# A change to a kernel

A Trainium2 kernel in Tile. Each change is traced through the code before it is run; then its result is given, and at the end why.

## The inputs

From the reference program:

~~~python
D_MODEL = 1024
BATCH = 1
SEQ = 256
DEPTH = 2
N_MIXERS = 4
GROUP_W = D_MODEL // N_MIXERS
HEAD_DIM = 64
N_HEADS = GROUP_W // HEAD_DIM
D_FF = 2816
FFN_RESID = 0.5
SC_WIDTH = 3
CHUNK = 128
CM_WIDTH = 31
RANK_W = 32
RANK_A = 32
RANK_G = 64
A_COLS = 3 * GROUP_W
B_COLS = 2 * GROUP_W
C_COLS = 3 * GROUP_W + RANK_W + RANK_A + RANK_G
D_COLS = 2 * GROUP_W
IN_COLS = A_COLS + B_COLS + C_COLS + D_COLS
RMS_EPS = 1e-6
LN_EPS = 1e-5
GN_EPS = 1e-5 * HEAD_DIM
kernel_name = "hybrid_headgroup_conv_gmlp_rwkv7_conformer"
_first_inputs = setup_inputs
_narrow_inputs = setup_inputs
~~~

The reference program's inputs, by name, type and shape:

~~~text
x: float32 [1, 256, 1024]
ffn1_pre_g: float32 [2, 1024]
ffn1_w_gate: float32 [2, 1024, 2816]
ffn1_w_up: float32 [2, 1024, 2816]
ffn1_w_down: float32 [2, 2816, 1024]
ffn1_post_g: float32 [2, 1024]
mix_pre_g: float32 [2, 1024]
w_in: float32 [2, 1024, 2688]
sc_conv_w: float32 [2, 3, 256]
sg_ln_w: float32 [2, 256]
sg_ln_b: float32 [2, 256]
sg_w: float32 [2, 4, 128, 128]
sg_b: float32 [2, 4, 128]
rk_mu: float32 [2, 896]
rk_w0: float32 [2, 256]
rk_w_up: float32 [2, 32, 256]
rk_a0: float32 [2, 256]
rk_a_up: float32 [2, 32, 256]
rk_g_up: float32 [2, 64, 256]
rk_k_k: float32 [2, 256]
rk_k_a: float32 [2, 256]
rk_r_k: float32 [2, 4, 64]
rk_ln_w: float32 [2, 256]
rk_ln_b: float32 [2, 256]
cm_conv_w: float32 [2, 31, 256]
cm_conv_b: float32 [2, 256]
cm_ln_w: float32 [2, 256]
cm_ln_b: float32 [2, 256]
w_out: float32 [2, 1024, 1024]
mix_post_g: float32 [2, 1024]
ffn2_pre_g: float32 [2, 1024]
ffn2_w_gate: float32 [2, 1024, 2816]
ffn2_w_up: float32 [2, 1024, 2816]
ffn2_w_down: float32 [2, 2816, 1024]
ffn2_post_g: float32 [2, 1024]
~~~

## The kernel

This version passes the check below.

~~~python
import math
from contextlib import ExitStack
import concourse.bass as bass
import concourse.tile as tile
from concourse import bass_utils, mybir
from concourse.masks import make_identity
from concourse._compat import with_exitstack
F32 = mybir.dt.float32
F32R = mybir.dt.float32r
U8 = mybir.dt.uint8
AF = mybir.ActivationFunctionType
ALU = mybir.AluOpType
P = 128
L = 2
D = 1024
F = 2816
NB = 2
KT = D // P
NG = F // 256
RMS_EPS = 1e-6
LN_EPS = 1e-5
GN_EPS = 64e-5
Q = 0.5 * math.exp(-0.5)
GROUPS = [("rk", 512), ("vl", 384), ("z", 512), ("ca", 512), ("gb", 256), ("uv", 512)]
COLS = {}
_n = 0
for _name, _w in (("g1", 8), ("gm", 8), ("g2", 8), ("sc", 6), ("cm", 62), ("cmb", 2), ("cmw", 2), ("cml", 2),
                  ("mu", 7), ("w0", 2), ("a0", 2), ("kk", 2), ("ka", 2), ("rk", 2), ("lnw", 2), ("lnb", 2),
                  ("sgb", 4)):
    COLS[_name] = (_n, _n + _w)
    _n += _w
NCOLS = _n
NM = 9
C1 = 12
C2 = 4
F1 = 8
F2 = 4
@with_exitstack
def trunk_kernel(ctx: ExitStack, tc: tile.TileContext, a, out):
    nc = tc.nc
    const = ctx.enter_context(tc.tile_pool(name="const", bufs=1))
    wp = ctx.enter_context(tc.tile_pool(name="wp", bufs=14))
    rawp = ctx.enter_context(tc.tile_pool(name="rawp", bufs=4))
    act = ctx.enter_context(tc.tile_pool(name="act", bufs=1))
    work = ctx.enter_context(tc.tile_pool(name="work", bufs=2))
    ps = ctx.enter_context(tc.tile_pool(name="ps", bufs=2, space=bass.MemoryType.PSUM))
    def acc_bank(name):
        return ps.tile([P, 512], F32, name=name, tag="acc", bufs=4)
    def mm_bank(name):
        return ps.tile([P, 512], F32, name=name, tag="mm", bufs=2)
    def tp_bank(name):
        return ps.tile([P, 512], F32, name=name, tag="tp", bufs=2)
    x = [act.tile([P, D], F32, name=f"x{b}") for b in range(NB)]
    nc.sync.dma_start(x[0], a["x"][0:P, :])
    ident = const.tile([P, P], F32, name="ident")
    make_identity(nc, ident)
    par = const.tile([P, L, NCOLS], F32, name="par")
    nc.scalar.dma_start(par, a["par"])
    masks = const.tile([P, NM, P], U8, name="masks")
    for m0, m1 in ((0, 8), (8, NM)):
        mraw = rawp.tile([P, 8, P], mybir.dt.int32, name="mraw", tag="raw")
        nc.scalar.dma_start(mraw[:, 0:m1 - m0, :], a["masks"][:, m0:m1, :])
        nc.vector.tensor_copy(masks[:, m0:m1, :], mraw[:, 0:m1 - m0, :])
    hind = const.tile([P, 8], F32, name="hind")
    nc.scalar.dma_start(hind, a["hind"])
    bones = const.tile([P, P], F32, name="bones")
    nc.scalar.dma_start(bones, a["bones"])
    nc.scalar.dma_start(x[1], a["x"][P:2 * P, :])
    ones = const.tile([P, P], F32, name="ones")
    nc.gpsimd.memset(ones, 1.0)
    mhalf = const.tile([P, 4], F32, name="mhalf")
    nc.gpsimd.memset(mhalf, -0.5)
    dpar = const.tile([P, L, 8], F32, name="dpar")
    for l in range(L):
        c0 = COLS["w0"][0]
        nc.gpsimd.tensor_scalar(out=dpar[:, l, 0:4], in0=par[:, l, c0:c0 + 4], scalar1=0.5, scalar2=0.0,
                                op0=ALU.mult, op1=ALU.add)
        c0 = COLS["ka"][0]
        nc.gpsimd.tensor_scalar(out=dpar[:, l, 4:6], in0=par[:, l, c0:c0 + 2], scalar1=0.5, scalar2=0.0,
                                op0=ALU.mult, op1=ALU.add)
        nc.gpsimd.tensor_scalar(out=dpar[:, l, 6:8], in0=par[:, l, c0:c0 + 2], scalar1=-0.5, scalar2=0.0,
                                op0=ALU.mult, op1=ALU.add)
    def col(l, name, j=0, n=1):
        c0 = COLS[name][0] + j
        return par[:, l, c0:c0 + n]
    wcount = [0]
    W2 = {2, 4, 7, 9, 11}
    def split(src, c0, n, shared):
        raw = rawp.tile([P, 1024], F32, name="raw", tag="raw")
        nc.sync.dma_start(raw[:, 0:n], src[:, c0:c0 + n])
        tag = "w"
        nb = 14
        if shared:
            if wcount[0] % 12 in W2:
                tag, nb = "w2", 10
            wcount[0] += 1
        hi = wp.tile([P, 1024], F32R, name="whi", tag=tag, bufs=nb)
        lo = wp.tile([P, 1024], F32R, name="wlo", tag=tag, bufs=nb)
        nc.scalar.copy(hi[:, 0:n], raw[:, 0:n])
        nc.vector.tensor_tensor(out=lo[:, 0:n], in0=raw[:, 0:n], in1=hi.bitcast(F32)[:, 0:n], op=ALU.subtract)
        return hi, lo
    def mm3(dst, sh, sl, hi, lo, c0, n, start, stop):
        nc.tensor.matmul(dst, lhsT=sh, rhs=hi[:, c0:c0 + n], start=start, stop=False)
        nc.tensor.matmul(dst, lhsT=sh, rhs=lo[:, c0:c0 + n], start=False, stop=False)
        nc.tensor.matmul(dst, lhsT=sl, rhs=hi[:, c0:c0 + n], start=False, stop=stop)
    def rsqrt(src, n, mul, eps, name):
        r = work.tile([P, 4], F32, name=name, tag=name, bufs=4)
        nc.gpsimd.tensor_scalar(out=r[:, 0:n], in0=src, scalar1=mul, scalar2=eps, op0=ALU.mult, op1=ALU.add)
        nc.gpsimd.tensor_tensor(out=r[:, 0:n], in0=r[:, 0:n], in1=mhalf[:, 0:n], op=ALU.pow)
        return r
    def prenorm(l, b, gname):
        xh = act.tile([P, KT, P], F32R, name=f"xh{b}")
        xl = act.tile([P, KT, P], F32R, name=f"xl{b}")
        g = col(l, gname, 0, 8)
        for h in range(2):
            tp = tp_bank("xT")
            for k in range(4):
                kk = 4 * h + k
                nc.tensor.transpose(tp[:, k * P:(k + 1) * P], x[b][:, kk * P:(kk + 1) * P], ident)
            xg = work.tile([P, 4, P], F32, name="xg", tag="f2", bufs=F2)
            nc.vector.tensor_tensor(out=xg, in0=tp.rearrange("p (k t) -> p k t", k=4),
                                    in1=g[:, 4 * h:4 * h + 4].unsqueeze(2).broadcast_to([P, 4, P]), op=ALU.mult)
            sl = slice(4 * h, 4 * h + 4)
            nc.scalar.copy(xh[:, sl, :], xg)
            nc.vector.tensor_tensor(out=xl[:, sl, :], in0=xg, in1=xh.bitcast(F32)[:, sl, :], op=ALU.subtract)
        sqs = work.tile([P, 512], F32, name="sqs", tag="f2", bufs=F2)
        ss = work.tile([P, 2], F32, name="ss", tag="ss", bufs=4)
        for h in range(2):
            nc.scalar.activation(out=sqs, in_=x[b][:, 512 * h:512 * h + 512], func=AF.Square, scale=1.0 / 32,
                                 accum_out=ss[:, h:h + 1])
        s1 = work.tile([P, 1], F32, name="s1", tag="s1", bufs=4)
        nc.gpsimd.tensor_tensor(out=s1, in0=ss[:, 0:1], in1=ss[:, 1:2], op=ALU.add)
        r = rsqrt(s1, 1, 1.0, RMS_EPS, "rpre")
        return xh, xl, r[:, 0:1]
    def postnorm(b, banks, gp, half):
        sqs = work.tile([P, 512], F32, name="sqs", tag="f2", bufs=F2)
        ss = work.tile([P, 2], F32, name="ss", tag="ss", bufs=4)
        for h in range(2):
            nc.scalar.activation(out=sqs, in_=banks[h], func=AF.Square, scale=1.0 / 32, accum_out=ss[:, h:h + 1])
        s1 = work.tile([P, 1], F32, name="s1", tag="s1", bufs=4)
        nc.gpsimd.tensor_tensor(out=s1, in0=ss[:, 0:1], in1=ss[:, 1:2], op=ALU.add)
        m = 4.0 if half else 1.0
        r = rsqrt(s1, 1, m, m * RMS_EPS, "rpost")
        for h in range(2):
            t = work.tile([P, 512], F32, name="pt", tag="f2", bufs=F2)
            hs = slice(512 * h, 512 * h + 512)
            nc.vector.scalar_tensor_tensor(out=t, in0=banks[h], scalar=r[:, 0:1], in1=gp[:, hs],
                                           op0=ALU.mult, op1=ALU.mult)
            nc.vector.tensor_tensor(out=x[b][:, hs], in0=x[b][:, hs], in1=t, op=ALU.add)
    def load_gp(idx):
        gp = act.tile([P, D], F32, name="gp")
        nc.scalar.dma_start(gp, a["post_g"][idx:idx + 1, :].broadcast_to([P, D]))
        return gp
    def ffn(l, f, nxt, first):
        src = a["ffn"][l, f]
        gp = load_gp(3 * l + 2 * f)
        X = nxt["X"]
        gu, dn = {}, {}
        hT, hs = {}, {}
        accs = [None, None]
        def prep_gu(i):
            gu[i] = []
            for u in range(2):
                raw = src[3 * i + u]
                gu[i] += [split(raw, 0, 1024, True), split(raw, 1024, 1024, True)]
        def prep_dn(i):
            raw = src[3 * i + 2]
            dn[i] = [split(raw, 0, 1024, True), split(raw, 1024, 1024, True)]
        def GU(b, i):
            xh, xl, r = X[b]
            pg = mm_bank("pgu")
            for k in range(KT):
                hi, lo = gu[i][k // 2]
                mm3(pg, xh[:, k, :], xl[:, k, :], hi, lo, (k % 2) * 512, 512, k == 0, k == KT - 1)
            s = work.tile([P, 256], F32, name="silu", tag="f1", bufs=F1)
            nc.scalar.activation(out=s, in_=pg[:, 0:256], func=AF.Silu, scale=r)
            h = work.tile([P, 256], F32, name="h", tag="f1", bufs=F1)
            nc.vector.scalar_tensor_tensor(out=h, in0=pg[:, 256:512], scalar=r, in1=s, op0=ALU.mult, op1=ALU.mult)
            hs[b, i] = h
        def TR(b, i):
            h = hs.pop((b, i))
            tp = tp_bank("hTp")
            for j in range(2):
                nc.tensor.transpose(tp[:, j * P:(j + 1) * P], h[:, j * P:(j + 1) * P], ident)
            hh = work.tile([P, 256], F32R, name="hh", tag="f1", bufs=F1)
            hl = work.tile([P, 256], F32R, name="hl", tag="f1", bufs=F1)
            nc.scalar.copy(hh, tp[:, 0:256])
            nc.vector.tensor_tensor(out=hl, in0=tp[:, 0:256], in1=hh.bitcast(F32), op=ALU.subtract)
            hT[b, i] = (hh, hl)
        def DN(b, i):
            if accs[b] is None:
                accs[b] = [acc_bank(f"dn{b}_{h}") for h in range(2)]
            hh, hl = hT.pop((b, i))
            for j in range(2):
                hi, lo = dn[i][j]
                first = i == 0 and j == 0
                last = i == NG - 1 and j == 1
                js = slice(j * P, (j + 1) * P)
                for h in range(2):
                    mm3(accs[b][h], hh[:, js], hl[:, js], hi, lo, 512 * h, 512, first, last)
        def finish(b):
            postnorm(b, accs[b], gp, True)
            nxt["start"](b)
        prep_gu(0)
        GU(0, 0)
        if first:
            GU(1, 0)
            TR(0, 0)
            TR(1, 0)
        prep_gu(1)
        GU(0, 1)
        if not first:
            TR(0, 0)
        prep_dn(0)
        DN(0, 0)
        TR(0, 1)
        if not first:
            GU(1, 0)
        GU(1, 1)
        if not first:
            TR(1, 0)
        DN(1, 0)
        TR(1, 1)
        for i in range(2, NG):
            prep_gu(i)
            GU(0, i)
            prep_dn(i - 1)
            DN(0, i - 1)
            TR(0, i)
            GU(1, i)
            if i == NG - 1:
                prep_dn(i)
                DN(0, i)
            DN(1, i - 1)
            TR(1, i)
        finish(0)
        DN(1, NG - 1)
        finish(1)
    def mix(l, nxt):
        gp = load_gp(3 * l + 1)
        X = nxt["X"]
        lora = act.tile([P, 768], F32, name="lora")
        nc.scalar.dma_start(lora, a["lora"][l])
        sgw = act.tile([P, 4, P], F32, name="sgw")
        nc.scalar.dma_start(sgw, a["sgw"][l])
        sgln = act.tile([P, 512], F32, name="sgln")
        nc.scalar.dma_start(sgln, a["sgln"][l:l + 1, :].broadcast_to([P, 512]))
        nc.gpsimd.affine_select(out=sgw, in_=sgw, pattern=[[0, 4], [1, P]], compare_op=ALU.is_ge,
                                fill=0.0, base=0, channel_multiplier=-1)
        def zero_tile(shape, name):
            t = wp.tile(shape, F32, name=name, tag="w2", bufs=10)
            nc.gpsimd.memset(t, 0.0)
            return t
        PB = [zero_tile([P, 4, 2, P], f"PB{b}") for b in range(NB)]
        PK = [zero_tile([P, 4, 2, P], f"PK{b}") for b in range(NB)]
        XX = [zero_tile([P, 2, 4, P], f"XX{b}") for b in range(NB)]
        yh = [wp.tile([P, 8, P], F32R, name=f"yh{b}", tag="w2", bufs=10) for b in range(NB)]
        yl = [wp.tile([P, 8, P], F32R, name=f"yl{b}", tag="w2", bufs=10) for b in range(NB)]
        for t in yh + yl:
            nc.gpsimd.memset(t.bitcast(F32)[:, 0, 0:1], 0.0)
        def emit_y(b, m, src, from_psum=False):
            sl = slice(2 * m, 2 * m + 2)
            nc.scalar.copy(yh[b][:, sl, :], src)
            nc.vector.tensor_tensor(out=yl[b][:, sl, :], in0=src, in1=yh[b].bitcast(F32)[:, sl, :], op=ALU.subtract)
        W = {}
        def prep(g):
            n = GROUPS[g][1]
            ps_ = []
            kper = 4 if n > 256 else 8
            for u in range(KT // kper):
                raw = a["win_" + GROUPS[g][0]][l, u]
                for s in range(2):
                    ps_.append(split(raw, s * kper // 2 * n, kper // 2 * n, False))
            W[g] = (ps_, kper // 2)
        def proj(g, b):
            n = GROUPS[g][1]
            xh, xl, r = X[b]
            pairs, kp = W[g]
            pg = mm_bank("pin")
            for k in range(KT):
                hi, lo = pairs[k // kp]
                mm3(pg[:, 0:n], xh[:, k, :], xl[:, k, :], hi, lo, (k % kp) * n, n, k == 0, k == KT - 1)
            return pg
        def t256(name):
            return work.tile([P, 256], F32, name=name, tag="f1", bufs=F1)
        def c256(name):
            return work.tile([P, 256], F32, name=name, tag="c1", bufs=C1)
        pc = [act.tile([P, 11, P + 1], F32, name=f"pc{b}") for b in range(NB)]
        nc.gpsimd.memset(pc[0][:, 0:7, 0:1], 0.0)
        R = [dict() for _ in range(NB)]
        def c_in(b):
            r = X[b][2]
            for g, n, j0, nj in ((0, 512, 0, 4), (1, 384, 4, 3)):
                pg = proj(g, b)
                ptok = work.tile([P, 512], F32, name="ptok", tag="f2", bufs=F2)
                nc.scalar.activation(out=ptok[:, 0:n], in_=pg[:, 0:n], func=AF.Copy, scale=r)
                tp = tp_bank("pcT")
                for j in range(nj):
                    nc.tensor.transpose(tp[:, j * P:(j + 1) * P], ptok[:, j * P:(j + 1) * P], ident)
                nc.scalar.copy(pc[b][:, j0:j0 + nj, 1:P + 1], tp[:, 0:nj * P].rearrange("p (j t) -> p j t", j=nj))
            if b == 0:
                nc.gpsimd.tensor_copy(pc[1][:, 0:7, 0:1], pc[0][:, 0:7, P:P + 1])
        def c_prep(b):
            S = R[b]
            pcb = pc[b]
            for j0, nj in ((4, 3), (0, 4)):
                diff = work.tile([P, nj, P], F32, name="diff", tag="c2", bufs=C2)
                nc.vector.tensor_tensor(out=diff, in0=pcb[:, j0:j0 + nj, 0:P], in1=pcb[:, j0:j0 + nj, 1:P + 1],
                                        op=ALU.subtract)
                for j in range(j0 + nj - 1, j0 - 1, -1):
                    nc.vector.scalar_tensor_tensor(out=pcb[:, j, 1:P + 1], in0=diff[:, j - j0, :],
                                                   scalar=col(l, "mu", j), in1=pcb[:, j, 1:P + 1],
                                                   op0=ALU.mult, op1=ALU.add)
            rT, kT, vT = pcb[:, 0:2, 1:P + 1], pcb[:, 2:4, 1:P + 1], pcb[:, 4:6, 1:P + 1]
            S["vT"] = vT
            lt = work.tile([P, P], F32, name="lt", tag="c1", bufs=C1)
            nc.scalar.activation(out=lt[0:32, :], in_=pcb[0:32, 6, 1:P + 1], func=AF.Tanh)
            nc.scalar.copy(lt[32:64, :], pcb[32:64, 6, 1:P + 1])
            nc.scalar.activation(out=lt[64:P, :], in_=pcb[64:P, 6, 1:P + 1], func=AF.Tanh, scale=0.5)
            nc.vector.tensor_scalar(out=lt[64:P, :], in0=lt[64:P, :], scalar1=0.5, scalar2=0.5,
                                    op0=ALU.mult, op1=ALU.add)
            wa = acc_bank("wa")
            gb_ = acc_bank("gx")
            for q in range(6):
                dst = wa[:, q * P:(q + 1) * P] if q < 4 else gb_[:, (q - 4) * P:(q - 3) * P]
                nc.tensor.matmul(dst, lhsT=lora[:, q * P:(q + 1) * P], rhs=lt, start=True, stop=True)
            th = work.tile([P, 4, P], F32, name="th", tag="c2", bufs=C2)
            for j in range(4):
                nc.scalar.activation(out=th[:, j, :], in_=wa[:, j * P:(j + 1) * P], func=AF.Tanh, scale=0.5,
                                     bias=dpar[:, l, j:j + 1])
            c = work.tile([P, 2, P + 1], F32, name="c", tag="c1", bufs=C1)
            nc.gpsimd.memset(c[:, :, 0:1], 0.0)
            for j in range(2):
                nc.vector.tensor_tensor_scan(out=c[:, j, 1:P + 1], data0=th[:, j, :], data1=ones, initial=0.0,
                                             op0=ALU.add, op1=ALU.add)
            cb = work.tile([P, 4], F32, name="cb", tag="cb")
            nc.vector.tensor_scalar(out=cb[:, 0:2], in0=c[:, :, 64], scalar1=Q, scalar2=None, op0=ALU.mult)
            nc.vector.tensor_scalar(out=cb[:, 2:4], in0=c[:, :, 64], scalar1=-Q, scalar2=None, op0=ALU.mult)
            ep = work.tile([P, 2, P + 1], F32, name="ep", tag="c1", bufs=C1)
            em = work.tile([P, 2, P + 1], F32, name="em", tag="c1", bufs=C1)
            for j in range(2):
                nc.scalar.activation(out=em[:, j, :], in_=c[:, j, :], func=AF.Exp, scale=Q, bias=cb[:, 2 + j:3 + j])
            for j in range(2):
                nc.scalar.activation(out=ep[:, j, :], in_=c[:, j, :], func=AF.Exp, scale=-Q, bias=cb[:, j:j + 1])
            edge = work.tile([P, 2], F32, name="edge", tag="edge")
            nc.vector.tensor_copy(edge, ep[:, :, P] if b == 0 else em[:, :, 0])
            S["edge"] = edge
            AT, BT = pcb[:, 7:9, 1:P + 1], pcb[:, 9:11, 1:P + 1]
            kk = work.tile([P, 2, P], F32, name="kk", tag="c1", bufs=C1)
            for j in range(2):
                nc.scalar.activation(out=kk[:, j, :], in_=kT[:, j, :], func=AF.Copy, scale=col(l, "kk", j))
            sq = work.tile([P, 2, P], F32, name="sq", tag="c1", bufs=C1)
            nc.scalar.activation(out=sq, in_=kk, func=AF.Square)
            for j in range(2):
                nc.tensor.matmul(gb_[:, 256:260], lhsT=sq[:, j, :], rhs=hind[:, 4 * j:4 * j + 4],
                                 start=j == 0, stop=j == 1)
            inv = work.tile([P, 4], F32, name="inv", tag="inv")
            nc.vector.tensor_scalar(out=inv, in0=gb_[:, 256:260], scalar1=1e-24, scalar2=None, op0=ALU.max)
            nc.vector.reciprocal(out=inv, in_=inv)
            inv64 = c256("inv64")
            nc.vector.tensor_copy(inv64.rearrange("p (h d) -> p h d", h=4),
                                  inv.unsqueeze(2).broadcast_to([P, 4, 64]))
            invT = acc_bank("invT")
            for j in range(2):
                nc.tensor.transpose(invT[:, j * P:(j + 1) * P], inv64[:, j * P:(j + 1) * P], ident)
            gT = work.tile([P, 2, P], F32, name="gT", tag="c1", bufs=C1)
            nc.scalar.copy(gT, gb_[:, 0:256].rearrange("p (j t) -> p j t", j=2))
            S["gT"] = gT
            nc.vector.scalar_tensor_tensor(out=BT, in0=th[:, 2:4, :], scalar=1.0, in1=kk, op0=ALU.add, op1=ALU.mult)
            nc.vector.scalar_tensor_tensor(out=BT, in0=BT, scalar=0.5, in1=em[:, :, 1:P + 1],
                                           op0=ALU.mult, op1=ALU.mult)
            nc.vector.tensor_tensor(out=kk, in0=kk, in1=ep[:, :, 0:P], op=ALU.mult)
            nc.vector.scalar_tensor_tensor(out=AT, in0=kk, scalar=-1.0,
                                           in1=invT[:, 0:256].rearrange("p (j t) -> p j t", j=2),
                                           op0=ALU.mult, op1=ALU.mult)
            k2 = work.tile([P, 2, P], F32, name="k2", tag="c1", bufs=C1)
            for j in range(2):
                nc.scalar.activation(out=k2[:, j, :], in_=th[:, 2 + j, :], func=AF.Identity,
                                     scale=dpar[:, l, 4 + j:5 + j], bias=dpar[:, l, 6 + j:7 + j])
            nc.vector.scalar_tensor_tensor(out=k2, in0=k2, scalar=1.0, in1=kT, op0=ALU.add, op1=ALU.mult)
            rkk = work.tile([P, 2, P], F32, name="rkk", tag="c1", bufs=C1)
            for j in range(2):
                nc.vector.scalar_tensor_tensor(out=rkk[:, j, :], in0=rT[:, j, :], scalar=col(l, "rk", j),
                                               in1=k2[:, j, :], op0=ALU.mult, op1=ALU.mult)
            nc.vector.tensor_tensor(out=rT, in0=rT, in1=ep[:, :, 1:P + 1], op=ALU.mult)
            nc.vector.tensor_tensor(out=kT, in0=k2, in1=em[:, :, 1:P + 1], op=ALU.mult)
            S["A"], S["R"], S["B"], S["K"] = AT, rT, BT, kT
            S["AR"] = [pcb[:, j:j + 8:7, 1:P + 1] for j in range(2)]
            tp = acc_bank("vtp")
            for j in range(2):
                nc.tensor.transpose(tp[:, j * P:(j + 1) * P], vT[:, j, :], ident)
            nc.tensor.matmul(tp[:, 256:512], lhsT=bones, rhs=rkk.rearrange("p j t -> p (j t)"),
                             start=True, stop=True)
            vt = c256("vt")
            nc.scalar.copy(vt, tp[:, 0:256])
            S["vt"] = vt
            nc.vector.tensor_tensor(out=vT, in0=tp[:, 256:512].rearrange("p (j t) -> p j t", j=2), in1=vT,
                                    op=ALU.mult)
            if b == 0:
                tb = acc_bank("btp")
                for j in range(2):
                    for i in range(2):
                        q = 2 * j + i
                        nc.tensor.transpose(tb[:, q * P:(q + 1) * P], (BT, kT)[i][:, j, :], ident)
                bt = work.tile([P, 4, P], F32, name="bt", tag="c2", bufs=C2)
                nc.scalar.copy(bt, tb.rearrange("p (q t) -> p q t", q=4))
                S["bt"] = bt
        def hp(h):
            return slice(64 * (h % 2), 64 * (h % 2) + 64)
        mP = masks[:, 0:2, :].unsqueeze(1).broadcast_to([P, 2, 2, P])
        def mL(i):
            return masks[:, 2 + i:3 + i, :].broadcast_to([P, 4, P])
        def c_pair(b):
            S = R[b]
            BK, AR = (S["B"], S["K"]), S["AR"]
            for i, dst in ((0, PB[b]), (1, PK[b])):
                pp = [acc_bank("pp0"), acc_bank("pp1")]
                for j in range(2):
                    for e in range(2):
                        nc.tensor.matmul(pp[e][:, j * 256:(j + 1) * 256], lhsT=BK[i][hp(e), j, :],
                                         rhs=AR[j][hp(e)], start=True, stop=True)
                dv = dst.rearrange("p (j e) i t -> p j e i t", e=2)
                for e in range(2):
                    nc.vector.copy_predicated(out=dv[:, :, e], mask=mP,
                                              data=pp[e].rearrange("p (h i t) -> p h i t", h=2, i=2))
        def c_lvl0(b):
            S = R[b]
            Xm, XT = XX[b][:, 0], XX[b][:, 1]
            S["Xm"], S["XT"] = Xm, XT
            lps = acc_bank("lps")
            for h in range(4):
                nc.tensor.transpose(lps[:, h * P:(h + 1) * P], PB[b][:, h, 1, :], ident)
            nc.gpsimd.tensor_copy(Xm, ident.unsqueeze(1).broadcast_to([P, 4, P]))
            nc.vector.copy_predicated(out=Xm, mask=mL(0), data=lps.rearrange("p (h t) -> p h t", h=4))
            tx(b)
        def tx(b):
            S = R[b]
            tp = acc_bank("xtp")
            for h in range(4):
                nc.tensor.transpose(tp[:, h * P:(h + 1) * P], S["Xm"][:, h, :], ident)
            nc.scalar.copy(S["XT"], tp.rearrange("p (h t) -> p h t", h=4))
        def c_z(b):
            S = R[b]
            zp = acc_bank("zp")
            for h in range(4):
                nc.tensor.matmul(zp[:, h * P:(h + 1) * P], lhsT=PB[b][:, h, 1, :], rhs=S["Xm"][:, h, :],
                                 start=True, stop=True)
            z = work.tile([P, 4, P], F32, name="zz", tag="c2", bufs=C2)
            nc.scalar.copy(z, zp.rearrange("p (h t) -> p h t", h=4))
            S["z"] = z
        def c_w(b, i):
            S = R[b]
            w = acc_bank("wps")
            last = i == 6
            for h in range(4):
                if last:
                    nc.tensor.matmul(w[:, h * P:(h + 1) * P], lhsT=S["z"][:, h, :], rhs=S["XT"][:, h, :],
                                     start=True, stop=True)
                else:
                    nc.tensor.matmul(w[:, h * P:(h + 1) * P], lhsT=S["XT"][:, h, :], rhs=S["z"][:, h, :],
                                     start=True, stop=True)
            nc.vector.copy_predicated(out=S["XT"] if last else S["Xm"], mask=mL(i),
                                      data=w.rearrange("p (h t) -> p h t", h=4))
            if not last:
                tx(b)
        def half(ap512, e):
            return ap512.rearrange("p (j e f d) -> p j e f d", j=2, e=2, f=2)[:, :, e, e, :]
        def c_u(b, S0):
            S = R[b]
            vt = S["vt"]
            xp = acc_bank("x0")
            for h in range(4):
                j = h // 2
                reg = xp[:, h * P:(h + 1) * P]
                nc.tensor.matmul(reg, lhsT=PK[b][:, h, 1, :], rhs=vt[:, j * P:(j + 1) * P], start=True,
                                 stop=S0 is None)
                if S0 is not None:
                    nc.tensor.matmul(reg, lhsT=S["A"][:, j, :], rhs=S0[:, j, :], start=False, stop=True)
            x0 = c256("x0s")
            x0v = x0.rearrange("p (j e d) -> p j e d", j=2, e=2)
            for e in range(2):
                nc.scalar.copy(x0v[:, :, e, :], half(xp, e))
            up = acc_bank("u")
            for h in range(4):
                j = h // 2
                nc.tensor.matmul(up[:, h * P:(h + 1) * P], lhsT=S["XT"][:, h, :], rhs=x0[:, j * P:(j + 1) * P],
                                 start=True, stop=True)
            u = c256("us")
            uv = u.rearrange("p (j e d) -> p j e d", j=2, e=2)
            for e in range(2):
                nc.scalar.copy(uv[:, :, e, :], half(up, e))
            S["u"] = u
        def c_state():
            S = R[0]
            sp = acc_bank("sp")
            for j in range(2):
                js = slice(j * P, (j + 1) * P)
                nc.tensor.matmul(sp[:, js], lhsT=S["bt"][:, 2 * j, :], rhs=S["u"][:, js], start=True, stop=False)
                nc.tensor.matmul(sp[:, js], lhsT=S["bt"][:, 2 * j + 1, :], rhs=S["vt"][:, js], start=False, stop=True)
            S0 = work.tile([P, 2, P], F32, name="S0", tag="c1", bufs=C1)
            nc.gpsimd.memset(S0, 0.0)
            for h in range(4):
                j, cs = h // 2, slice(64 * (h % 2), 64 * (h % 2) + 64)
                nc.vector.tensor_scalar(out=S0[hp(h), j, cs], in0=sp[hp(h), h // 2 * P + cs.start:h // 2 * P + cs.stop],
                                        scalar1=S["edge"][hp(h), j:j + 1], scalar2=R[1]["edge"][hp(h), j:j + 1],
                                        op0=ALU.mult, op1=ALU.mult)
            return S0
        def c_y(b, S0):
            S = R[b]
            vt = S["vt"]
            yp = acc_bank("yp")
            for h in range(4):
                j = h // 2
                js = slice(j * P, (j + 1) * P)
                reg = yp[:, h * P:(h + 1) * P]
                nc.tensor.matmul(reg, lhsT=PK[b][:, h, 0, :], rhs=vt[:, js], start=True, stop=False)
                if S0 is not None:
                    nc.tensor.matmul(reg, lhsT=S["R"][:, j, :], rhs=S0[:, j, :], start=False, stop=False)
                nc.tensor.matmul(reg, lhsT=PB[b][:, h, 0, :], rhs=S["u"][:, js], start=False, stop=True)
            st = work.tile([P, 4, 6], F32, name="st", tag="st")
            mv = work.tile([P, 4, 2], F32, name="mv", tag="mv")
            def reg64(h):
                c0 = h * P + 64 * (h % 2)
                return yp[:, c0:c0 + 64]
            for h in range(4):
                nc.vector.bn_stats(out=st[:, h, :], in_=reg64(h))
            for h in range(4):
                nc.vector.bn_aggr(out=mv[:, h, :], in_=st[:, h, :])
            rs = rsqrt(mv[:, :, 1], 4, 1.0, GN_EPS, "rgn")
            yn = c256("yn")
            for h in range(4):
                nc.vector.tensor_scalar(out=yn[:, 64 * h:64 * h + 64], in0=reg64(h), scalar1=mv[:, h, 0:1],
                                        scalar2=rs[:, h:h + 1], op0=ALU.subtract, op1=ALU.mult)
            tp = acc_bank("ynT")
            for j in range(2):
                nc.tensor.transpose(tp[:, j * P:(j + 1) * P], yn[:, j * P:(j + 1) * P], ident)
            o = work.tile([P, 2, P], F32, name="oc", tag="c1", bufs=C1)
            for j in range(2):
                nc.scalar.activation(out=o[:, j, :], in_=tp[:, j * P:(j + 1) * P], func=AF.Identity,
                                     scale=col(l, "lnw", j), bias=col(l, "lnb", j))
            nc.vector.tensor_tensor(out=o, in0=o, in1=S["vT"], op=ALU.add)
            nc.vector.tensor_tensor(out=o, in0=o, in1=S["gT"], op=ALU.mult)
            emit_y(b, 2, o)
        zT = act.tile([P, 2, 256 + 30], F32, name="zT")
        nc.gpsimd.memset(zT[:, :, 0:30], 0.0)
        ca_T = act.tile([P, 2, 256 + 2], F32, name="caT")
        nc.gpsimd.memset(ca_T[:, :, 0:2], 0.0)
        def ln_stats(src, eps, name):
            st = work.tile([P, 6], F32, name="st1", tag="st1")
            mv = work.tile([P, 2], F32, name=name + "mv", tag=name + "mv")
            nc.vector.bn_stats(out=st, in_=src)
            nc.vector.bn_aggr(out=mv, in_=st)
            return mv, rsqrt(mv[:, 1:2], 1, 1.0, eps, name)
        def d_in(b):
            pg = proj(2, b)
            r = X[b][2]
            rh = work.tile([P, 1], F32, name="rh", tag="rh")
            nc.gpsimd.tensor_scalar(out=rh, in0=r, scalar1=0.5, scalar2=0.0, op0=ALU.mult, op1=ALU.add)
            tz = t256("tk")
            nc.scalar.activation(out=tz, in_=pg[:, 256:512], func=AF.Tanh, scale=rh)
            nc.vector.tensor_scalar(out=tz, in0=tz, scalar1=0.5, scalar2=0.5, op0=ALU.mult, op1=ALU.add)
            z = t256("tk")
            nc.vector.scalar_tensor_tensor(out=z, in0=pg[:, 0:256], scalar=r, in1=tz, op0=ALU.mult, op1=ALU.mult)
            tp = tp_bank("zTp")
            for j in range(2):
                nc.tensor.transpose(tp[:, j * P:(j + 1) * P], z[:, j * P:(j + 1) * P], ident)
            nc.scalar.copy(zT[:, :, 30 + P * b:30 + P * b + P], tp[:, 0:256].rearrange("p (j t) -> p j t", j=2))
        def d_conv():
            zc = act.tile([P, 2, 256], F32, name="zc")
            for j in range(2):
                nc.scalar.activation(out=zc[:, j, :], in_=zT[:, j, 0:256], func=AF.Identity,
                                     scale=col(l, "cm", 31 * j), bias=col(l, "cmb", j))
            for k in range(1, 31):
                for j in range(2):
                    nc.vector.scalar_tensor_tensor(out=zc[:, j, :], in0=zT[:, j, k:k + 256],
                                                   scalar=col(l, "cm", 31 * j + k), in1=zc[:, j, :],
                                                   op0=ALU.mult, op1=ALU.add)
            return zc
        def d_out(b, zc):
            tp = tp_bank("zcT")
            for j in range(2):
                nc.tensor.transpose(tp[:, j * P:(j + 1) * P], zc[:, j, b * P:(b + 1) * P], ident)
            mv, rs = ln_stats(tp[:, 0:256], LN_EPS, "dln")
            zn = t256("tk")
            nc.vector.tensor_scalar(out=zn, in0=tp[:, 0:256], scalar1=mv[:, 0:1], scalar2=rs[:, 0:1],
                                    op0=ALU.subtract, op1=ALU.mult)
            t2 = tp_bank("znT")
            for j in range(2):
                nc.tensor.transpose(t2[:, j * P:(j + 1) * P], zn[:, j * P:(j + 1) * P], ident)
            yd = work.tile([P, 2, P], F32, name="yd", tag="f1", bufs=F1)
            for j in range(2):
                nc.scalar.activation(out=yd[:, j, :], in_=t2[:, j * P:(j + 1) * P], func=AF.Silu,
                                     scale=col(l, "cmw", j), bias=col(l, "cml", j))
            emit_y(b, 3, yd)
        def a_in(b):
            r = X[b][2]
            pg = proj(3, b)
            gc = t256("tk")
            nc.scalar.activation(out=gc, in_=pg[:, 0:256], func=AF.Copy, scale=r)
            ca = t256("tk")
            nc.vector.scalar_tensor_tensor(out=ca, in0=pg[:, 256:512], scalar=r, in1=gc, op0=ALU.mult, op1=ALU.mult)
            tp = tp_bank("caTp")
            for j in range(2):
                nc.tensor.transpose(tp[:, j * P:(j + 1) * P], ca[:, j * P:(j + 1) * P], ident)
            nc.scalar.copy(ca_T[:, :, 2 + P * b:2 + P * b + P], tp[:, 0:256].rearrange("p (j t) -> p j t", j=2))
        def a_out(b):
            r = X[b][2]
            pg = proj(4, b)
            gb = t256("tk")
            nc.scalar.activation(out=gb, in_=pg[:, 0:256], func=AF.Copy, scale=r)
            tp = tp_bank("gbT")
            for j in range(2):
                nc.tensor.transpose(tp[:, j * P:(j + 1) * P], gb[:, j * P:(j + 1) * P], ident)
            o = work.tile([P, 2, P], F32, name="ao", tag="f1", bufs=F1)
            for j in range(2):
                s = ca_T[:, j, :]
                nc.scalar.activation(out=o[:, j, :], in_=s[:, b * P:b * P + P], func=AF.Copy,
                                     scale=col(l, "sc", 3 * j))
                for k in (1, 2):
                    nc.vector.scalar_tensor_tensor(out=o[:, j, :], in0=s[:, b * P + k:b * P + k + P],
                                                   scalar=col(l, "sc", 3 * j + k), in1=o[:, j, :],
                                                   op0=ALU.mult, op1=ALU.add)
            nc.vector.tensor_tensor(out=o, in0=o, in1=tp[:, 0:256].rearrange("p (j t) -> p j t", j=2), op=ALU.mult)
            emit_y(b, 0, o)
        def b_in(b):
            r = X[b][2]
            pg = proj(5, b)
            uv = work.tile([P, 512], F32, name="uvt", tag="f2", bufs=F2)
            nc.scalar.activation(out=uv, in_=pg, func=AF.Copy, scale=r)
            v = uv[:, 256:512]
            mv, rs = ln_stats(v, LN_EPS, "bln")
            vn = t256("tk")
            nc.vector.tensor_scalar(out=vn, in0=v, scalar1=mv[:, 0:1], scalar2=rs[:, 0:1],
                                    op0=ALU.subtract, op1=ALU.mult)
            nc.vector.tensor_tensor(out=vn, in0=vn, in1=sgln[:, 0:256], op=ALU.mult)
            nc.vector.tensor_tensor(out=vn, in0=vn, in1=sgln[:, 256:512], op=ALU.add)
            sp = tp_bank("sg")
            for h in range(4):
                j = h // 2
                nc.tensor.matmul(sp[:, h * P:(h + 1) * P], lhsT=sgw[:, h, :], rhs=vn[:, j * P:(j + 1) * P],
                                 start=True, stop=True)
            yb = t256("tk")
            for h in range(4):
                c0 = h * P + 64 * (h % 2)
                hs = slice(64 * h, 64 * h + 64)
                nc.vector.scalar_tensor_tensor(out=yb[:, hs], in0=sp[:, c0:c0 + 64], scalar=col(l, "sgb", h),
                                               in1=uv[:, hs], op0=ALU.add, op1=ALU.mult)
            tp = tp_bank("ybT")
            for j in range(2):
                nc.tensor.transpose(tp[:, j * P:(j + 1) * P], yb[:, j * P:(j + 1) * P], ident)
            emit_y(b, 1, tp[:, 0:256].rearrange("p (j t) -> p j t", j=2))
        wo = []
        def prep_out():
            for u in range(4):
                raw = a["wout"][l, u]
                wo.extend([split(raw, 0, 1024, False), split(raw, 1024, 1024, False)])
        def wout(b, banks, ks, first, last):
            for n, k in enumerate(ks):
                hi, lo = wo[k]
                for h in range(2):
                    mm3(banks[h], yh[b][:, KORD[k], :], yl[b][:, KORD[k], :], hi, lo, 512 * h, 512,
                        first and n == 0, last and n == len(ks) - 1)
        prep(0)
        prep(1)
        c_in(0)
        c_prep(0)
        c_in(1)
        c_prep(1)
        prep(2)
        d_in(0)
        d_in(1)
        c_pair(0)
        c_lvl0(0)
        c_pair(1)
        c_lvl0(1)
        for i in range(1, 7):
            for b in range(NB):
                c_z(b)
            for b in range(NB):
                c_w(b, i)
        c_u(0, None)
        S0 = c_state()
        c_u(1, S0)
        c_y(0, None)
        c_y(1, S0)
        prep(3)
        a_in(0)
        a_in(1)
        prep(4)
        a_out(0)
        a_out(1)
        prep(5)
        b_in(0)
        b_in(1)
        zc = d_conv()
        prep_out()
        for b in range(NB):
            d_out(b, zc)
        for b in range(NB):
            banks = [mm_bank("wo"), mm_bank("wo")] if b == 0 else [acc_bank("wo"), acc_bank("wo")]
            wout(b, banks, range(0, 6), True, False)
            wout(b, banks, range(6, 8), False, True)
            postnorm(b, banks, gp, False)
            nxt["start"](b)
    phases = []
    for l in range(L):
        phases += [("ffn", l, 0, "g1"), ("mix", l, 0, "gm"), ("ffn", l, 1, "g2")]
    cur = {"X": [prenorm(0, b, "g1") for b in range(NB)]}
    for n, (kind, l, f, _) in enumerate(phases):
        nx = {"X": [None, None]}
        if n + 1 < len(phases):
            nl, ng = phases[n + 1][1], phases[n + 1][3]
            def start(b, nl=nl, ng=ng, nx=nx):
                nx["X"][b] = prenorm(nl, b, ng)
        else:
            def start(b):
                nc.sync.dma_start(out[b * P:(b + 1) * P, :], x[b])
        step = {"X": cur["X"], "start": start}
        if kind == "ffn":
            ffn(l, f, step, n == 0)
        else:
            mix(l, step)
        cur = nx
KORD = [0, 1, 2, 3, 6, 7, 4, 5]
def _masks():
    import numpy as np
    p = np.arange(P)[:, None]
    q = np.arange(P)[None, :]
    m = np.zeros((P, NM, P), np.int32)
    m[:, 0] = p <= q
    m[:, 1] = p < q
    for i in range(7):
        w = 1 << i
        low = ((p // w) % 2 == 1) & ((q // w) == (p // w) - 1)
        m[:, 2 + i] = low.T if i == 6 else low
    return m
def _pack(inp):
    import numpy as np
    g = {k: np.asarray(v) for k, v in inp.items()}
    o = {"x": g["x"].reshape(256, D)}
    ffn = np.empty((L, 2, 3 * NG, P, 2048), np.float32)
    for f in (0, 1):
        n = f"ffn{f + 1}_"
        for l in range(L):
            gate = g[n + "w_gate"][l].reshape(2, 4, P, NG, 256)
            up = g[n + "w_up"][l].reshape(2, 4, P, NG, 256)
            gu = np.concatenate([gate, up], axis=-1).transpose(3, 0, 2, 1, 4).reshape(NG, 2, P, 2048)
            dn = g[n + "w_down"][l].reshape(NG, 2, P, D).transpose(0, 2, 1, 3).reshape(NG, P, 2048)
            v = ffn[l, f].reshape(NG, 3, P, 2048)
            v[:, 0:2] = gu
            v[:, 2] = dn
    o["ffn"] = ffn
    A0, B0, C0, D0 = 0, 768, 1280, 2176
    start = {"rk": C0, "vl": C0 + 512, "z": D0, "ca": A0 + 256, "gb": A0, "uv": B0}
    for name, n in GROUPS:
        c = g["w_in"][:, :, start[name]:start[name] + n]
        kper = 4 if n > 256 else 8
        o["win_" + name] = np.ascontiguousarray(
            c.reshape(L, KT // kper, kper, P, n).transpose(0, 1, 3, 2, 4)).reshape(L, KT // kper, P, kper * n)
    wo = g["w_out"].reshape(L, KT, P, D)[:, KORD]
    o["wout"] = np.ascontiguousarray(wo.reshape(L, 4, 2, P, D).transpose(0, 1, 3, 2, 4)).reshape(L, 4, P, 2048)
    par = np.empty((P, L, NCOLS), np.float32)
    def put(name, arr):
        c0, c1 = COLS[name]
        par[:, :, c0:c1] = arr
    def chan(v):
        return v.reshape(L, -1, P).transpose(2, 0, 1)
    put("g1", chan(g["ffn1_pre_g"]))
    put("gm", chan(g["mix_pre_g"]))
    put("g2", chan(g["ffn2_pre_g"]))
    put("sc", g["sc_conv_w"].reshape(L, 3, 2, P).transpose(3, 0, 2, 1).reshape(P, L, 6))
    put("cm", g["cm_conv_w"].reshape(L, 31, 2, P).transpose(3, 0, 2, 1).reshape(P, L, 62))
    put("cmb", chan(g["cm_conv_b"]))
    put("cmw", chan(g["cm_ln_w"]))
    put("cml", chan(g["cm_ln_b"]))
    put("mu", chan(g["rk_mu"]))
    put("w0", chan(g["rk_w0"]))
    put("a0", chan(g["rk_a0"]))
    put("kk", chan(g["rk_k_k"]))
    put("ka", chan(g["rk_k_a"]))
    put("rk", chan(g["rk_r_k"].reshape(L, 256)))
    put("lnw", chan(g["rk_ln_w"]))
    put("lnb", chan(g["rk_ln_b"]))
    put("sgb", g["sg_b"].transpose(2, 0, 1))
    o["par"] = par
    lora = np.zeros((L, P, 3, 256), np.float32)
    lora[:, 0:32, 0] = g["rk_w_up"]
    lora[:, 32:64, 1] = g["rk_a_up"]
    lora[:, 64:P, 2] = g["rk_g_up"]
    o["lora"] = lora.reshape(L, P, 768)
    o["sgw"] = np.ascontiguousarray(g["sg_w"].transpose(0, 3, 1, 2))
    o["sgln"] = np.concatenate([g["sg_ln_w"], g["sg_ln_b"]], axis=1)
    o["post_g"] = np.stack([g["ffn1_post_g"], g["mix_post_g"], g["ffn2_post_g"]], axis=1).reshape(3 * L, D)
    o["masks"] = _masks()
    hind = np.zeros((P, 2, 4), np.float32)
    for j in range(2):
        for e in range(2):
            hind[64 * e:64 * e + 64, j, 2 * j + e] = 1.0
    o["hind"] = hind.reshape(P, 8)
    bones = np.zeros((P, P), np.float32)
    bones[:64, :64] = 1.0
    bones[64:, 64:] = 1.0
    o["bones"] = bones
    return o
def kernel(**inputs):
    import numpy as np
    import concourse.bacc as bacc
    from concourse.bass_utils import run_bass_kernel_spmd
    nc = bacc.Bacc("TRN2", target_bir_lowering=False, num_devices=1)
    arrays, aps = {}, {}
    for name, v in _pack(inputs).items():
        v = np.ascontiguousarray(v)
        arrays["in_" + name] = v
        aps[name] = nc.dram_tensor("in_" + name, v.shape, mybir.dt.from_np(v.dtype), kind="ExternalInput").ap()
    out = nc.dram_tensor("out", (256, D), F32, kind="ExternalOutput").ap()
    with tile.TileContext(nc) as tc:
        trunk_kernel(tc, aps, out)
    r = run_bass_kernel_spmd(nc, [arrays], core_ids=[0])
    return r.results[0]["out"].reshape(1, 256, D)
~~~

## The check

Each version is built for the chip and then run in the instruction-level simulator with its race detector on. The run must end, and the outputs must be finite and agree with the reference within bounds. A version can fail by a data race, a semaphore race, a deadlock, NaN or inf, wrong values, a read of memory that it has not written, or a refusal by the build. The simulator fills memory that was never written with NaN and refuses most reads of bytes that still belong to an earlier tile. Tile gives a tile its slot at its first write; tiles of one tag take their slots in the order in which the code first writes them, while other ready work may be reordered; a deadlock over slots is found when the kernel is built.

## Change 1, to the kernel above

~~~diff
--- before.py
+++ after.py
@@ -50,36 +50,37 @@
         return ps.tile([P, 512], F32, name=name, tag="mm", bufs=2)
     def tp_bank(name):
         return ps.tile([P, 512], F32, name=name, tag="tp", bufs=2)
+    def later(dst, src):
+        tc.keep_in_program_order(nc.sync.dma_start(dst, src))
     x = [act.tile([P, D], F32, name=f"x{b}") for b in range(NB)]
-    nc.sync.dma_start(x[0], a["x"][0:P, :])
+    par = const.tile([P, L, NCOLS], F32, name="par")
+    nc.sync.dma_start(par, a["par"])
+    for h in range(2):
+        nc.sync.dma_start(x[0][:, 512 * h:512 * h + 512], a["x"][0:P, 512 * h:512 * h + 512])
     ident = const.tile([P, P], F32, name="ident")
     make_identity(nc, ident)
-    par = const.tile([P, L, NCOLS], F32, name="par")
-    nc.scalar.dma_start(par, a["par"])
-    masks = const.tile([P, NM, P], U8, name="masks")
-    for m0, m1 in ((0, 8), (8, NM)):
-        mraw = rawp.tile([P, 8, P], mybir.dt.int32, name="mraw", tag="raw")
-        nc.scalar.dma_start(mraw[:, 0:m1 - m0, :], a["masks"][:, m0:m1, :])
-        nc.vector.tensor_copy(masks[:, m0:m1, :], mraw[:, 0:m1 - m0, :])
-    hind = const.tile([P, 8], F32, name="hind")
-    nc.scalar.dma_start(hind, a["hind"])
-    bones = const.tile([P, P], F32, name="bones")
-    nc.scalar.dma_start(bones, a["bones"])
-    nc.scalar.dma_start(x[1], a["x"][P:2 * P, :])
+    mhalf = const.tile([P, 4], F32, name="mhalf")
+    nc.gpsimd.memset(mhalf, -0.5)
+    warm = const.tile([P, 1], F32, name="warm")
+    nc.scalar.activation(out=warm, in_=mhalf[:, 0:1], func=AF.Silu)
     ones = const.tile([P, P], F32, name="ones")
     nc.gpsimd.memset(ones, 1.0)
-    mhalf = const.tile([P, 4], F32, name="mhalf")
-    nc.gpsimd.memset(mhalf, -0.5)
+    masks = const.tile([P, NM, P], U8, name="masks")
+    hind = const.tile([P, 8], F32, name="hind")
+    bones = const.tile([P, P], F32, name="bones")
     dpar = const.tile([P, L, 8], F32, name="dpar")
-    for l in range(L):
-        c0 = COLS["w0"][0]
-        nc.gpsimd.tensor_scalar(out=dpar[:, l, 0:4], in0=par[:, l, c0:c0 + 4], scalar1=0.5, scalar2=0.0,
-                                op0=ALU.mult, op1=ALU.add)
-        c0 = COLS["ka"][0]
-        nc.gpsimd.tensor_scalar(out=dpar[:, l, 4:6], in0=par[:, l, c0:c0 + 2], scalar1=0.5, scalar2=0.0,
-                                op0=ALU.mult, op1=ALU.add)
-        nc.gpsimd.tensor_scalar(out=dpar[:, l, 6:8], in0=par[:, l, c0:c0 + 2], scalar1=-0.5, scalar2=0.0,
-                                op0=ALU.mult, op1=ALU.add)
+    def late_constants():
+        for m0, m1 in ((0, 4), (4, 8), (8, NM)):
+            mraw = work.tile([P, 4, P], mybir.dt.int32, name="mraw", tag="c2", bufs=C2)
+            later(mraw[:, 0:m1 - m0, :], a["masks"][:, m0:m1, :])
+            nc.vector.tensor_copy(masks[:, m0:m1, :], mraw[:, 0:m1 - m0, :])
+        later(hind, a["hind"])
+        later(bones, a["bones"])
+        for l in range(L):
+            for d0, name, n, f in ((0, "w0", 4, 0.5), (4, "ka", 2, 0.5), (6, "ka", 2, -0.5)):
+                c0 = COLS[name][0]
+                nc.gpsimd.tensor_scalar(out=dpar[:, l, d0:d0 + n], in0=par[:, l, c0:c0 + n], scalar1=f, scalar2=0.0,
+                                        op0=ALU.mult, op1=ALU.add)
     def col(l, name, j=0, n=1):
         c0 = COLS[name][0] + j
         return par[:, l, c0:c0 + n]
@@ -108,6 +109,11 @@
         nc.gpsimd.tensor_scalar(out=r[:, 0:n], in0=src, scalar1=mul, scalar2=eps, op0=ALU.mult, op1=ALU.add)
         nc.gpsimd.tensor_tensor(out=r[:, 0:n], in0=r[:, 0:n], in1=mhalf[:, 0:n], op=ALU.pow)
         return r
+    def rms(ss, eps, name):
+        r = work.tile([P, 1], F32, name=name, tag=name, bufs=4)
+        nc.gpsimd.scalar_tensor_tensor(out=r, in0=ss[:, 0:1], scalar=eps, in1=ss[:, 1:2], op0=ALU.add, op1=ALU.add)
+        nc.gpsimd.tensor_tensor(out=r, in0=r, in1=mhalf[:, 0:1], op=ALU.pow)
+        return r
     def prenorm(l, b, gname):
         xh = act.tile([P, KT, P], F32R, name=f"xh{b}")
         xl = act.tile([P, KT, P], F32R, name=f"xl{b}")
@@ -128,19 +134,15 @@
         for h in range(2):
             nc.scalar.activation(out=sqs, in_=x[b][:, 512 * h:512 * h + 512], func=AF.Square, scale=1.0 / 32,
                                  accum_out=ss[:, h:h + 1])
-        s1 = work.tile([P, 1], F32, name="s1", tag="s1", bufs=4)
-        nc.gpsimd.tensor_tensor(out=s1, in0=ss[:, 0:1], in1=ss[:, 1:2], op=ALU.add)
-        r = rsqrt(s1, 1, 1.0, RMS_EPS, "rpre")
+        r = rms(ss, RMS_EPS, "rpre")
         return xh, xl, r[:, 0:1]
     def postnorm(b, banks, gp, half):
         sqs = work.tile([P, 512], F32, name="sqs", tag="f2", bufs=F2)
         ss = work.tile([P, 2], F32, name="ss", tag="ss", bufs=4)
         for h in range(2):
-            nc.scalar.activation(out=sqs, in_=banks[h], func=AF.Square, scale=1.0 / 32, accum_out=ss[:, h:h + 1])
-        s1 = work.tile([P, 1], F32, name="s1", tag="s1", bufs=4)
-        nc.gpsimd.tensor_tensor(out=s1, in0=ss[:, 0:1], in1=ss[:, 1:2], op=ALU.add)
-        m = 4.0 if half else 1.0
-        r = rsqrt(s1, 1, m, m * RMS_EPS, "rpost")
+            nc.scalar.activation(out=sqs, in_=banks[h], func=AF.Square, scale=(2.0 if half else 1.0) / 32,
+                                 accum_out=ss[:, h:h + 1])
+        r = rms(ss, (4.0 if half else 1.0) * RMS_EPS, "rpost")
         for h in range(2):
             t = work.tile([P, 512], F32, name="pt", tag="f2", bufs=F2)
             hs = slice(512 * h, 512 * h + 512)
@@ -149,11 +151,10 @@
             nc.vector.tensor_tensor(out=x[b][:, hs], in0=x[b][:, hs], in1=t, op=ALU.add)
     def load_gp(idx):
         gp = act.tile([P, D], F32, name="gp")
-        nc.scalar.dma_start(gp, a["post_g"][idx:idx + 1, :].broadcast_to([P, D]))
+        later(gp, a["post_g"][idx:idx + 1, :].broadcast_to([P, D]))
         return gp
     def ffn(l, f, nxt, first):
         src = a["ffn"][l, f]
-        gp = load_gp(3 * l + 2 * f)
         X = nxt["X"]
         gu, dn = {}, {}
         hT, hs = {}, {}
@@ -162,7 +163,10 @@
             gu[i] = []
             for u in range(2):
                 raw = src[3 * i + u]
-                gu[i] += [split(raw, 0, 1024, True), split(raw, 1024, 1024, True)]
+                for h in range(2):
+                    gu[i].append(split(raw, 1024 * h, 1024, True))
+                if first and i == 0 and u == 0:
+                    nxt["load_x1"]()
         def prep_dn(i):
             raw = src[3 * i + 2]
             dn[i] = [split(raw, 0, 1024, True), split(raw, 1024, 1024, True)]
@@ -204,6 +208,7 @@
         prep_gu(0)
         GU(0, 0)
         if first:
+            X[1] = prenorm(0, 1, "g1")
             GU(1, 0)
             TR(0, 0)
             TR(1, 0)
@@ -220,10 +225,13 @@
         if not first:
             TR(1, 0)
         DN(1, 0)
-        TR(1, 1)
+        gp = load_gp(3 * l + 2 * f)
         for i in range(2, NG):
+            if first and i == 3:
+                late_constants()
             prep_gu(i)
             GU(0, i)
+            TR(1, i - 1)
             prep_dn(i - 1)
             DN(0, i - 1)
             TR(0, i)
@@ -232,7 +240,8 @@
                 prep_dn(i)
                 DN(0, i)
             DN(1, i - 1)
-            TR(1, i)
+            if i == NG - 1:
+                TR(1, i)
         finish(0)
         DN(1, NG - 1)
         finish(1)
@@ -240,11 +249,11 @@
         gp = load_gp(3 * l + 1)
         X = nxt["X"]
         lora = act.tile([P, 768], F32, name="lora")
-        nc.scalar.dma_start(lora, a["lora"][l])
+        later(lora, a["lora"][l])
         sgw = act.tile([P, 4, P], F32, name="sgw")
-        nc.scalar.dma_start(sgw, a["sgw"][l])
+        later(sgw, a["sgw"][l])
         sgln = act.tile([P, 512], F32, name="sgln")
-        nc.scalar.dma_start(sgln, a["sgln"][l:l + 1, :].broadcast_to([P, 512]))
+        later(sgln, a["sgln"][l:l + 1, :].broadcast_to([P, 512]))
         nc.gpsimd.affine_select(out=sgw, in_=sgw, pattern=[[0, 4], [1, P]], compare_op=ALU.is_ge,
                                 fill=0.0, base=0, channel_multiplier=-1)
         def zero_tile(shape, name):
@@ -459,10 +468,16 @@
                 else:
                     nc.tensor.matmul(w[:, h * P:(h + 1) * P], lhsT=S["XT"][:, h, :], rhs=S["z"][:, h, :],
                                      start=True, stop=True)
-            nc.vector.copy_predicated(out=S["XT"] if last else S["Xm"], mask=mL(i),
-                                      data=w.rearrange("p (h t) -> p h t", h=4))
-            if not last:
-                tx(b)
+            wv = w.rearrange("p (h t) -> p h t", h=4)
+            if last:
+                nc.scalar.copy(S["XT"][0:64, :, 64:P], wv[0:64, :, 64:P])
+                return
+            if i == 5:
+                for q in (32, 96):
+                    nc.scalar.copy(S["Xm"][q:q + 32, :, q - 32:q], wv[q:q + 32, :, q - 32:q])
+            else:
+                nc.vector.copy_predicated(out=S["Xm"], mask=mL(i), data=wv)
+            tx(b)
         def half(ap512, e):
             return ap512.rearrange("p (j e f d) -> p j e f d", j=2, e=2, f=2)[:, :, e, e, :]
         def c_u(b, S0):
@@ -705,7 +720,9 @@
     phases = []
     for l in range(L):
         phases += [("ffn", l, 0, "g1"), ("mix", l, 0, "gm"), ("ffn", l, 1, "g2")]
-    cur = {"X": [prenorm(0, b, "g1") for b in range(NB)]}
+    def load_x1():
+        later(x[1], a["x"][P:2 * P, :])
+    cur = {"X": [prenorm(0, 0, "g1"), None]}
     for n, (kind, l, f, _) in enumerate(phases):
         nx = {"X": [None, None]}
         if n + 1 < len(phases):
@@ -715,7 +732,7 @@
         else:
             def start(b):
                 nc.sync.dma_start(out[b * P:(b + 1) * P, :], x[b])
-        step = {"X": cur["X"], "start": start}
+        step = {"X": cur["X"], "start": start, "load_x1": load_x1}
         if kind == "ffn":
             ffn(l, f, step, n == 0)
         else:
~~~

### Trace

1. The hunks, in order.
- Prologue: adds `later` (a sync DMA wrapped in `tc.keep_in_program_order`). `par` and two halves of `x[0]` go on sync. `warm` is added. `masks`, `hind`, `bones` and `dpar` are filled in `late_constants`, with `mraw` on tag `c2` as [P,4,P].
- `rms` is added: a GpSimd `scalar_tensor_tensor` plus `pow`.
- `prenorm` and `postnorm` use `rms`. Tag `s1` goes and `rpre`/`rpost` shrink to [P,1].
- `load_gp` uses `later`, and `ffn` calls it after `DN(1, 0)`.
- `prep_gu` calls `nxt["load_x1"]()` once. `X[1]` is built inside the first `ffn`.
- `TR(1, i)` moves into the next trip, after `GU(0, i)`.
- `mix` loads `lora`, `sgw` and `sgln` through `later`.
- `c_w`: levels 5 and 6 become ScalarE block copies.
- The driver starts with `[prenorm(0, 0, "g1"), None]` and `step` gains `load_x1`.

2. Prologue writers and readers. `par` is written by `nc.sync.dma_start(par, a["par"])` before `prenorm(0, 0)` reads `g1`. The two halves 0:512 and 512:1024 cover `x[0]`. `mhalf` is set before `warm` reads `mhalf[:, 0:1]`, and `warm` is a [P,1] fp32 tile that nobody reads. Tile orders these by its dependency tracking, so nothing here is read unwritten.

3. Are the late constants written before their first readers? `late_constants()` runs at `first and i == 3`, in phase 0. The readers are `dpar` in `c_prep`, `hind` and `bones` there, and `masks` in `c_pair`, `c_lvl0` and `c_w`, all in `mix`, which is phase 1 or later. Mask ranges 0:4, 4:8 and 8:9 cover NM = 9, with trip sizes 4, 4 and 1 inside a [P,4,P] tile. The `dpar` ranges 0:4, 4:6 and 6:8 with factors 0.5, 0.5 and -0.5 are the old ones. `w0` has 2 columns followed directly by `a0` with 2, so n = 4 spans both as before. Closed.

4. Does `mraw` fit tag `c2`? A slot is 4·128·4 = 2048 bytes, the size of `th`, `bt` and `zz`. Three allocations meet 4 slots, and no other `c2` tile is live during the first `ffn`. Space elsewhere: `s1` (4 slots) leaves, one small `warm` arrives. There is no meaningful growth.

5. `rms`, values. It computes (ss0 + eps) + ss1, then pow -0.5. The old form was (ss0 + ss1)·mul + mul·eps. For half = True the Square scale is 2/32, so each sum carries a factor 4, and eps is 4·RMS_EPS. This is equal to rounding. Full: scale 1/32 and eps 1e-6, the same. `mhalf[:, 0:1]` is [P,1], matching `r`, and `r[:, 0:1]` on a [P,1] tile is valid.

6. `rms`, legality. `in0=ss[:, 0:1]`, `in1=ss[:, 1:2]` and `out=r` are SBUF fp32, so the rule that GpSimd has no PSUM access holds. The scalar is an immediate. The kernel's other `scalar_tensor_tensor` calls are on VectorE; the Trainium skill does not say whether the GpSimd form exists. It names no ban either, and this remains a residual risk rather than a finding. The `pow` that follows reads what the first wrote; the Trainium skill warns that Pool instructions do not order the Q7 cores against each other, but both work on the same partitions, and Tile supplies semaphores besides.

7. `X[1]` in the first `ffn`. `cur["X"]` is a list; `X = nxt["X"]` is the same object, since `step` holds `cur["X"]`. `X[1] = prenorm(0, 1, "g1")` precedes `GU(1, 0)`, the first use of `X[1]`. `x[1]` is filled by `load_x1` inside `prep_gu(0)`, earlier in code than that prenorm. Does `first` inside `prep_gu` resolve? `DN` assigns a local `first` of its own; `prep_gu` does not assign it, so it closes over the parameter. `step["load_x1"]` exists for every phase. Closed.

8. `gp` moves. `finish` reads `gp` by closure, and `gp = load_gp(3 * l + 2 * f)` runs before any `finish`. The tag has one slot. The previous holder's last reader is the earlier phase's `postnorm(1, …)`, earlier in code, so the slot does come free.

9. Can kept order on the sync queue lock? A `later` DMA may wait for its tile: `gp` in `mix` waits for `finish(1)` of the previous `ffn`. If it heads the queue, the raw loads behind it wait. `finish(1)` needs only weights whose raw loads come earlier in code, hence ahead in the queue. `lora`, `sgw` and `sgln` wait for the earlier layer's readers in the same way. For `late_constants`, `mraw` finds free slots at once, while `hind` and `bones` have fresh slots. `load_x1` likewise writes a fresh tile. Every wait points backwards in the code; no cycle. The method `keep_in_program_order` itself is defined outside the printed lines.

10. Moved `TR`, keys. Trip i = 2: `TR(1, 1)` pops `hs[1,1]`, made by `GU(1, 1)`, and `DN(1, 1)` later in the trip pops `hT[1,1]`. Trip i = 6: `TR(1, 5)` then `DN(1, 5)`. Trip i = 10: `TR(1, 9)`, `DN(0, 9)`, `TR(0, 10)`, `GU(1, 10)`, `DN(0, 10)`, `DN(1, 9)`, `TR(1, 10)`; after `finish(0)`, `DN(1, 10)` uses it. Each key is made once and popped once.

11. Moved `TR`, slots of tag `f1` (8). Entering a middle trip the live tiles are hh/hl of (0,i-1) and h of (1,i-1): 3. `GU(0, i)` adds silu and h: 5. `TR(1, i-1)` adds hh and hl: 7, then frees h(1) and silu is already dead: 5. `DN(0, i-1)` frees 2, `TR(0, i)` adds 2 and frees h, and `GU(1, i)` adds 2. The peak stays within 8.
Strict rotation also closes in steady state: each trip allocates 8, and `hh` of (0,i) replaces hh of (0,i-1), whose last reader `DN(0, i-1)` precedes it.
In a later `ffn`, rotation would put `GU(0, 2)` on the slots of hh/hl (0,1), read by `DN(0, 1)` a little later. Slots come from a free pool, though, and those of silu, h (1,0) and hh, hl (1,0) are free by then. Closed.

12. PSUM for the moved pieces. `tp` has 2 banks; each transpose group of `TR` is drained by copies that need only `f1` slots. `mm` has 2 banks, drained by silu and h. `prenorm(0, 1)` uses `tp` twice between `GU(0, 0)` and `GU(1, 0)`, plus three `f2` tiles of 4. No bank is held across a wait on itself.

13. Level 5 of `c_w`. `mL(5)` is mask index 7, w = 32: p//32 odd and q//32 = p//32 - 1. That is rows 32:64 with columns 0:32, and rows 96:128 with columns 64:96. The loop `q in (32, 96)` copies `wv[q:q + 32, :, q - 32:q]`, exactly these. Level 6 is transposed with w = 64: rows 0:64, columns 64:128, copied into `S["XT"]`. Exact.

14. Those copies as instructions. Partition starts are 32, 96 and 0, with counts 32, 32 and 64, inside the 128; input and output share partitions. ScalarE may read PSUM, and the output is fp32 SBUF. The `wps` bank was fully written by four 128-column matmuls. After level 5 `tx(b)` runs, and at level 6 the early `return` skips it, as before. Tile orders these writes against the matmuls reading `Xm` and `XT`.

15. Weighing. No data, slot or value fault was found. The riskiest new access is the delayed `masks`/`hind`/`bones`/`dpar` fill; it is closed by `late_constants()` at `i == 3` of the first `ffn`, with all readers in `mix`. The residual doubts are the GpSimd `scalar_tensor_tensor` and the unseen scheduling call, either of which would show as a build refusal. The forecast is a pass.

Verdict before the run: it passes the check (chance of passing: 85 in 100).

### Result

The version was refused by the build.

~~~text
ValueError: I-119: Engine Pool is invalid for TensorScalarPtr instruction. Must be DVE. A scalar_tensor_tensor runs only on the Vector engine (DVE), and the compiler refuses the program. Use nc.vector.scalar_tensor_tensor
  line 834, in kernel: trunk_kernel(tc, aps, out)
  line 725, in trunk_kernel: cur = {"X": [prenorm(0, 0, "g1"), None]}
  line 137, in prenorm: r = rms(ss, RMS_EPS, "rpre")
  line 114, in rms: nc.gpsimd.scalar_tensor_tensor(out=r, in0=ss[:, 0:1], scalar=eps, in1=ss[:, 1:2], op0=ALU.add, op1=ALU.add)
~~~

## Trying a fix

The message refuses a TensorScalarPtr instruction on Pool and says that a `scalar_tensor_tensor` runs only on VectorE. Its lowest line points at the first instruction of the new helper `rms`, reached from `prenorm(0, 0, "g1")` before the first phase. Step 6 met the same call but left it as a residual risk. The change set it off by fusing the old GpSimd `tensor_tensor` and `tensor_scalar` into one GpSimd `scalar_tensor_tensor`. The repair can supply (ss0 + eps) + ss1 from an engine that has the form. Moving that one call to `nc.vector` keeps the fusion, the values and the smaller tiles; going back to two GpSimd instructions would undo it. `postnorm` shares the helper, so the same edit mends it. Every other printed `scalar_tensor_tensor` is already on VectorE.

~~~diff
--- before.py
+++ after.py
@@ -112,5 +112,5 @@
     def rms(ss, eps, name):
         r = work.tile([P, 1], F32, name=name, tag=name, bufs=4)
-        nc.gpsimd.scalar_tensor_tensor(out=r, in0=ss[:, 0:1], scalar=eps, in1=ss[:, 1:2], op0=ALU.add, op1=ALU.add)
+        nc.vector.scalar_tensor_tensor(out=r, in0=ss[:, 0:1], scalar=eps, in1=ss[:, 1:2], op0=ALU.add, op1=ALU.add)
         nc.gpsimd.tensor_tensor(out=r, in0=r, in1=mhalf[:, 0:1], op=ALU.pow)
         return r
~~~

All operands are fp32 SBUF columns starting at partition 0, and the form has an immediate scalar already used on VectorE in `c_prep`. Tile orders ScalarE's sums, the VectorE add and the GpSimd `pow` on `r`. No tile or slot count changes. The refusal came in the first `prenorm`, before any call of `later`, so a fault in `keep_in_program_order`, the late loads or the block copies may still be hidden. That weighs as a modest risk. Chance of passing: 86 in 100.

The patched version passed the check.

The run confirms that the Vector engine takes the fused sum and that the rest of the change, built and simulated here together, meets the check; no hunk was tested alone, and the patched version was not run on a chip. The patch cures the fault for the check. It gives up having both steps of `rms` on GpSimd: the add now sits in VectorE's queue and `pow` waits across engines. No other printed line needs mending.

## Why change 1 failed

The rule that decides the case is about the engine alone: a `scalar_tensor_tensor` is an instruction of the Vector engine, and the build refuses it on GpSimd whatever its shapes, values and memory. The rule comes from the build's own message.

Before the change these lines were protected by the split: GpSimd ran a `tensor_tensor` add into `s1` and then the `tensor_scalar` inside `rsqrt`, and it runs both forms.

On a chip. The build refuses this version, so no program exists and nothing reaches a chip.

The trace in hindsight. Step 6 went wrong. It met the right instruction and noted that "The kernel's other `scalar_tensor_tensor` calls are on VectorE", then set it down as "a residual risk rather than a finding". Having found no ban was taken as nearly a permission. Step 15 ranked the call below the late constants and still forecast a pass.

The kernel before the change held a hint. Its printed `nc.gpsimd` calls are only `tensor_scalar`, `tensor_tensor`, `tensor_copy`, `memset` and `affine_select`, while every `scalar_tensor_tensor` is `nc.vector`, even for all-SBUF operands as in `d_conv`. That pattern points to the rule without stating it. The step's checks of memory, dtype and the immediate scalar were true but did not bear on whether the engine has the instruction.

The slot counts in step 11 and the block ranges in step 13 recount correctly. The patched version, which keeps both pieces, passed.

To carry over. When a change fuses GpSimd steps into one instruction, check that GpSimd has that instruction, apart from operand memory and dtype: `scalar_tensor_tensor` is refused on Pool and belongs on `nc.vector`.
